# A change to a kernel

A Trainium2 kernel in Tile for eight cores. Each change is traced through the code before it is run; then its result is given, and at the end why.

## The inputs

From the reference program:

~~~python
D_MODEL = 1024
BATCH = 1
SEQ = 2048
DEPTH = 2
N_MIXERS = 3
BLOCK = 128
NORM_EPS = 1e-6
SB_HEADS = 16
SB_HEAD_DIM = 64
SB_WIDTH = SB_HEADS * SB_HEAD_DIM
MLA_HEADS = 8
MLA_NOPE_DIM = 128
MLA_ROPE_DIM = 64
MLA_QK_DIM = MLA_NOPE_DIM + MLA_ROPE_DIM
MLA_V_DIM = 128
MLA_Q_RANK = 256
MLA_KV_RANK = 128
MLA_WIDTH = MLA_HEADS * MLA_V_DIM
ROPE_THETA = 10000.0
SWA_HEADS = 16
SWA_KV_HEADS = 4
SWA_GROUP = SWA_HEADS // SWA_KV_HEADS
SWA_HEAD_DIM = 64
SWA_WINDOW = 128
SWA_WIDTH = SWA_HEADS * SWA_HEAD_DIM
kernel_name = 'hybrid_sb_mla_swa_gated_trunk'
_drawn_inputs = setup_float32
def setup_float32(seed: int = 0) -> dict:
    key = jax.random.key(0)
    ks = jax.random.split(key, 24)
    sb_in = 4 * SB_WIDTH
    mla_in = MLA_Q_RANK + MLA_KV_RANK + MLA_ROPE_DIM + MLA_WIDTH
    swa_in = SWA_WIDTH + 2 * SWA_KV_HEADS * SWA_HEAD_DIM + SWA_WIDTH
    return {
        'x': jax.random.normal(ks[0], (BATCH, SEQ, D_MODEL), jnp.float32),
        'l0_norm': _gain(ks[1], D_MODEL),
        'l0_w_in': _dense(ks[2], D_MODEL, sb_in),
        'l0_w_out': _dense(ks[3], SB_WIDTH, D_MODEL),
        'l1_norm': _gain(ks[4], D_MODEL),
        'l1_w_in': _dense(ks[5], D_MODEL, mla_in),
        'l1_q_a_norm': _gain(ks[6], MLA_Q_RANK),
        'l1_w_uq': _dense(ks[7], MLA_Q_RANK, MLA_HEADS * MLA_QK_DIM),
        'l1_kv_a_norm': _gain(ks[8], MLA_KV_RANK),
        'l1_w_ukv': _dense(ks[9], MLA_KV_RANK, MLA_HEADS * (MLA_NOPE_DIM + MLA_V_DIM)),
        'l1_q_head_norm': _gain(ks[10], MLA_QK_DIM),
        'l1_k_head_norm': _gain(ks[11], MLA_QK_DIM),
        'l1_w_out': _dense(ks[12], MLA_WIDTH, D_MODEL),
        'l2_norm': _gain(ks[13], D_MODEL),
        'l2_w_in': _dense(ks[14], D_MODEL, swa_in),
        'l2_q_head_norm': _gain(ks[15], SWA_HEAD_DIM),
        'l2_k_head_norm': _gain(ks[16], SWA_HEAD_DIM),
        'l2_sinks': 0.5 * jax.random.normal(ks[17], (SWA_HEADS,), jnp.float32),
        'l2_w_out': _dense(ks[18], SWA_WIDTH, D_MODEL),
        'l3_norm': _gain(ks[19], D_MODEL),
        'l3_w_in': _dense(ks[20], D_MODEL, sb_in),
        'l3_w_out': _dense(ks[21], SB_WIDTH, D_MODEL),
    }
def setup_float32(seed=0):
    import zlib
    import numpy as np
    out = dict(_drawn_inputs(seed))
    spreads = {}
    factors = {'l0_norm': 4.636,
     'l1_norm': 8.0,
     'l1_q_a_norm': 8.0,
     'l1_kv_a_norm': 8.0,
     'l1_q_head_norm': 8.0,
     'l1_k_head_norm': 8.0}
    for name, (base, spread) in spreads.items():
        noise = np.random.default_rng([zlib.crc32(name.encode()), seed]).standard_normal(out[name].shape)
        drawn = base * np.exp(spread * noise) if base else spread * noise
        out[name] = __import__('jax').numpy.asarray(drawn.astype(out[name].dtype))
    for name, factor in factors.items():
        out[name] = (out[name] * factor).astype(out[name].dtype)
    return out
def setup_inputs():
    return {k: jnp.asarray(v).astype(jnp.bfloat16) for k, v in setup_float32(0).items()}
~~~

## The kernel

This version passes the check below.

~~~python
import math
import numpy as np
import ml_dtypes
import concourse.bass as bass
from concourse import mybir
AF = mybir.ActivationFunctionType
OP = mybir.AluOpType
AX = mybir.AxisListType
BF = mybir.dt.bfloat16
F16 = mybir.dt.float16
F32 = mybir.dt.float32
I32 = mybir.dt.int32
GROUPS = [list(range(8))]
S = 2048
D = 1024
EPS = 1e-6
CORES = ("core_a", "core_b", "hbm")
def input_shard_spec():
    return {
        "l1_w_uq": (None, CORES),
        "l1_w_ukv": (None, CORES),
    }
class _Off:
    def __init__(self, t, lo):
        self.t, self.lo = t, lo
    def __getitem__(self, idx):
        a, b, c = idx
        return self.t[a, b, c.start - self.lo:c.stop - self.lo]
def _consts():
    ident = np.eye(128, dtype=np.float32)
    i = np.arange(128)
    tri = np.where(i[:, None] > i[None, :], -1.0, 0.0).astype(np.float32)
    neg8 = np.full((128, 128), -1.0, np.float32)
    ones = np.ones((128, 128), np.float32)
    sel = np.zeros((128, 128), np.float32)
    sel[:64] = 1.0
    fold = np.tile(np.eye(64, dtype=np.float32), (2, 2))
    c = np.concatenate([ident, tri, neg8, ones, sel, fold], axis=1)
    half = 32
    inv = (10000.0 ** (-np.arange(half, dtype=np.float32) / half)).astype(np.float32)
    ang = inv[:, None] * np.arange(S, dtype=np.float32)[None, :]
    cos, sin = np.cos(ang), np.sin(ang)
    cs = np.concatenate([cos, cos, -sin, sin], axis=0).astype(np.float32)
    causal = np.where(i[None, :] <= i[:, None], 0.0, -1.0e9).astype(np.float32)
    dif = np.eye(128, dtype=np.float32) - np.eye(128, k=-1, dtype=np.float32)
    nxt = np.zeros((128, 128), np.float32)
    nxt[0, 127] = -1.0
    upper = np.triu(np.ones((128, 128), np.float32), 1)
    return np.concatenate([c, causal, dif, nxt, upper], axis=1).astype(ml_dtypes.bfloat16), cs
class _Fill:
    def __init__(self):
        self.gens = []
    def add(self, *gens):
        self.gens.extend(gens)
    def step(self, n=1):
        while n and self.gens:
            try:
                next(self.gens[0])
                n -= 1
            except StopIteration:
                self.gens.pop(0)
    def drain(self):
        self.step(10 ** 9)
def take(g, n):
    for _ in range(n):
        next(g, None)
        yield
def _space(n):
    for _ in range(n):
        yield
def kernel(tc, ins, outs):
    nc = tc.nc
    x = ins["x"]
    out = outs[0]
    c_np, cs_np = _consts()
    c_dram = nc.inline_tensor(c_np)
    cs_dram = nc.inline_tensor(cs_np)
    csh_dram = nc.inline_tensor(cs_np.astype(np.float16))
    pid = nc.sync.partition_id()
    with tc.sbuf_pool(name="cst", bufs=1) as cst, \
         tc.sbuf_pool(name="wp", bufs=1) as wp, \
         tc.sbuf_pool(name="act", bufs=1) as act, \
         tc.sbuf_pool(name="wk", bufs=2) as wk, \
         tc.sbuf_pool(name="lp", bufs=13) as lp, \
         tc.psum_pool(name="pz", bufs=2) as pz, \
         tc.psum_pool(name="pm", bufs=2) as pm, \
         tc.psum_pool(name="po", bufs=2) as po, \
         tc.manual_schedule():
        warm = cst.tile([128, 2], F32, name="warm")
        nc.vector.memset(warm[:], 0.0)
        nc.scalar.activation(warm[:, 0:1], warm[:, 1:2], AF.Softplus)
        xn = []
        for a in range(2):
            t = act.tile([128, D], BF, name=f"xn{a}")
            for b in range(2):
                nc.sync.dma_start(out=t[b * 64:(b + 1) * 64, :], in_=x[0, bass.ds(pid * 64 + (2 * a + b) * 512, 64), :])
            xn.append(t)
        g0 = cst.tile([128, 8], BF, name="g0")
        nc.sync.dma_start(g0[:], ins["l0_norm"][:].rearrange("(k p) -> p k", p=128))
        cb = cst.tile([128, 10 * 128], BF, name="cb")
        nc.sync.dma_start(cb[:], c_dram[:, :])
        ident, tri, ones, sel, fold = (cb[:, 0:128], cb[:, 128:256], cb[:, 384:512], cb[:, 512:640], cb[:, 640:768])
        causal = cb[:, 768:896]
        dif = cb[:, 896:1024]
        nxt = cb[:, 1024:1152]
        upper = cb[:, 1152:1280]
        w0 = wp.tile([128, 8, 512], BF, name="w0", tag="w0")
        def load_w0(js):
            for j in js:
                nc.sync.dma_start(
                    out=w0[:, :, j * 128:(j + 1) * 128],
                    in_=ins["l0_w_in"][:, bass.ds(pid * 128 + j * 1024, 128)].rearrange("(k p) f -> p k f", p=128))
        load_w0((0,))
        identf = cst.tile([128, 128], F32, name="identf")
        rmask = cst.tile([128, 8, 16], F32, name="rmask")
        nc.gpsimd.memset(rmask[:], 1.0)
        nc.gpsimd.memset(rmask[:, :, 0:1], 0.0)
        c64 = cst.tile([128, 1], F16, name="c64")
        nc.vector.memset(c64[:], 0.5)
        onesf = cst.tile([128, 128], F32, name="onesf")
        nc.gpsimd.memset(onesf[:], 1.0)
        def rstd(dst, ssq, dim, shape, extra=1.0):
            xs = wk.tile(shape, F32, name=f"nx{len(cnt)}", tag=f"nx{shape[1]}", bufs=1)
            t = wk.tile(shape, F32, name=f"nt{len(cnt)}", tag=f"nt{shape[1]}", bufs=1)
            cnt.append(0)
            g = 1.0 / 0.375 ** 2
            nc.vector.tensor_scalar(xs[:], ssq, g / dim, g * EPS, OP.mult, OP.add)
            nc.vector.tensor_scalar(dst.bitcast(I32), xs[:].bitcast(I32), -0.5, 1597463007.0, OP.mult, OP.add)
            nc.vector.tensor_tensor(t[:], dst, dst, OP.mult)
            nc.vector.tensor_tensor(t[:], t[:], xs[:], OP.mult)
            nc.vector.scalar_tensor_tensor(t[:], t[:], -10.0 / 3.0, t[:], OP.add, OP.mult)
            nc.vector.scalar_tensor_tensor(dst, t[:], 5.0, dst, OP.add, OP.mult)
        cnt = []
        xh = [lp.tile([128, 8, 128], F16, name=f"xh{a}", tag="L") for a in range(2)]
        x01 = wp.tile([128, 2, 8, 8, 64], F16, name="x01", tag="x01")
        x23 = wp.tile([128, 2, 8, 8, 64], F16, name="x23", tag="x23")
        xc = [x01[:, 0], x01[:, 1], x23[:, 0], x23[:, 1]]
        def gather_x(c):
            with tc.collective(replica_groups=GROUPS, shared_outs=[xc[c]], sems=1) as cc:
                (r,) = cc.sems
                inc = cc.remote_dma_broadcast_einops(xc[c], xh[c // 2][:, :, (c % 2) * 64:(c % 2) * 64 + 64], remote_sem=r, repeat="R p k t -> S p R k t")
                cc.wait_inc(r, inc, acquire=[xc[c]])
        s0 = wk.tile([128, 2], F32, name="s0", tag="s0", bufs=1)
        r0 = wk.tile([128, 2], F32, name="r0", tag="r0", bufs=1)
        for a in range(2):
            junk = lp.tile([128, D], BF, name=f"junk{a}", tag="L")
            nc.scalar.activation(junk[:], xn[a][:], AF.Square, accum_out=s0[:, a:a + 1])
        for a in range(2):
            rstd(r0[:, a:a + 1], s0[:, a:a + 1], D, [128, 1])
            dh = wk.tile([128, 128], F16, name=f"dh{a}", tag="dg", bufs=6)
            dl = wk.tile([128, 128], F16, name=f"dl{a}", tag="dg", bufs=6)
            nc.vector.tensor_scalar(dh[:], ident, r0[:, a:a + 1], None, OP.mult)
            nc.vector.scalar_tensor_tensor(dl[:], ident, r0[:, a:a + 1], dh[:], OP.mult, OP.subtract)
            t = xn[a]
            for q in range(2):
                pp = pm.tile([128, 4, 128], F32, name=f"xt{a}{q}", tag="mm")
                for k in range(4):
                    kk = q * 4 + k
                    nc.tensor.matmul(pp[:, k, :], t[:, kk * 128:(kk + 1) * 128], dh[:], start=True, stop=False)
                    nc.tensor.matmul(pp[:, k, :], t[:, kk * 128:(kk + 1) * 128], dl[:], start=False, stop=True)
                qs = slice(q * 4, q * 4 + 4)
                nc.vector.tensor_tensor(xh[a][:, qs, :], pp[:], g0[:, qs].unsqueeze(2).to_broadcast([128, 4, 128]), OP.mult)
            gather_x(2 * a)
            if a == 0:
                nc.gpsimd.tensor_copy(w0[0:1, 0, 128:512:128], xh[0][0:1, 7, 0:3])
                load_w0((1, 3, 2))
            gather_x(2 * a + 1)
        qT = act.tile([128, S], F16, name="qT")
        kT = act.tile([128, S], F16, name="kT")
        sg = act.tile([128, S], F16, name="sg")
        v = act.tile([128, 16, 128], F16, name="v")
        dv = act.tile([128, 20, 128], F16, name="dv")
        v0n = act.tile([128, 128], F16, name="v0n")
        v0b = act.tile([128, 128], F32, name="v0b")
        og = act.tile([128, S], F16, name="og")
        nc.vector.memset(v0n[:], 0.0)
        mode = ["B", 0]
        def ps_tile(shape, name):
            if mode[0] == "A":
                mode[1] += 1
                if mode[1] % 3 == 0:
                    return po.tile(shape, F32, name=name, tag="o")
            return pm.tile(shape, F32, name=name, tag="mm")
        def proj0(c):
            cs = slice(c * 512, (c + 1) * 512)
            xT = xc[c]
            for n, (j, dst) in enumerate(((0, qT), (1, kT), (3, sg))):
                pp = ps_tile([128, 512], f"pj{c}{j}")
                for k in range(8):
                    nc.tensor.matmul(pp[:], w0[:, k, j * 128:(j + 1) * 128], xT[:, :, k, :], start=(k == 0), stop=(k == 7))
                    if k == 3:
                        yield
                nc.vector.tensor_copy(dst[:, cs], pp[:])
                yield
            pv = ps_tile([128, 4, 128], f"pv{c}")
            for t in range(4):
                for k in range(8):
                    for e in range(2):
                        nc.tensor.matmul(pv[e * 64:(e + 1) * 64, t, :], xT[:, t * 2 + e, k, :], w0[:, k, 256:384],
                                         start=(k == 0), stop=(k == 7), skip_group_check=True)
                if t == 1:
                    yield
            nc.vector.tensor_copy(v[:, c * 4:c * 4 + 4, :], pv[:])
            yield
            if c == 0:
                nc.vector.tensor_scalar(v0n[0:1, :], v[0:1, 0, :], -1.0, None, OP.mult)
                pb = pm.tile([128, 128], F32, name="pb", tag="mm")
                nc.tensor.matmul(pb[:], ones, v0n[:], start=True, stop=True)
                nc.vector.tensor_copy(v0b[:], pb[:])
            lo = 4 * c - 1 if c else 0
            for part in range(2 if c else 1):
                if part:
                    pd = pm.tile([128, 128], F32, name=f"pd{c}1", tag="mm")
                    blocks = [4 * c - 1]
                else:
                    pd = pm.tile([128, 4, 128], F32, name=f"pd{c}0", tag="mm")
                    blocks = range(4 * c, 4 * c + 4)
                for b in blocks:
                    dst = pd[:] if part else pd[:, b - 4 * c, :]
                    end = b == 4 * c + 3
                    nc.tensor.matmul(dst, dif, v[:, b, :], start=True, stop=end)
                    if not end:
                        nc.tensor.matmul(dst, nxt, v[:, b + 1, :], start=False, stop=True)
                if part:
                    nc.vector.tensor_copy(dv[:, c * 5 - 1, :], pd[:])
                else:
                    nc.vector.tensor_copy(dv[:, c * 5:c * 5 + 4, :], pd[:])
            yield
        L = {}
        W = {}
        A = {}
        TH = {}
        SL = {}
        OA = {}
        def phase_a(c):
            R = 4 * c + 4
            C = po.tile([128, 4, 2, 16], F32, name=f"C{c}", tag="o")
            nc.vector.memset(C[:], 0.0)
            def colsum(j):
                lt = L[c, j]
                for tb in range(max(0, j - 4 * c), 4):
                    for h in range(2):
                        nc.tensor.matmul(C[:, tb, h, R - 1 - j:R - j], lt[:, h, tb * 128:(tb + 1) * 128], ones[:, 0:1], start=True, stop=True)
            for j in range(4 * c + 3, -1, -1):
                lo = max(0, j - 4 * c) * 128
                ts = slice(c * 512 + lo, (c + 1) * 512)
                z = pz.tile([128, 2, 512], F32, name=f"za{c}_{j}", tag="z")
                for h in range(2):
                    hp = slice(h * 64, h * 64 + 64)
                    nc.tensor.matmul(z[:, h, lo:512], kT[hp, j * 128:(j + 1) * 128], qT[hp, ts], start=True, stop=True)
                if lo and c == 0:
                    lt = lp.tile([128, 2, 512], F16, name=f"L{c}_{j}", tag="L")
                elif lo:
                    lt = _Off(lp.tile([128, 2, 512 - lo], F16, name=f"L{c}_{j}", tag=f"L{lo}", bufs=1), lo)
                else:
                    lt = lp.tile([128, 2, 512], F16, name=f"L{c}_{j}", tag="L")
                nc.scalar.activation(lt[:, :, lo:512], z[:, :, lo:512], AF.Softplus, scale=0.125)
                if j >= 4 * c:
                    blk = lt[:, :, lo:lo + 128]
                    nc.gpsimd.affine_select(out=blk, in_=blk, pattern=[[0, 2], [1, 128]], compare_op=OP.is_gt, fill=0.0,
                                            base=0, channel_multiplier=-1)
                L[c, j] = lt
                if j + 2 <= 4 * c + 3:
                    colsum(j + 2)
                yield
            colsum(1)
            colsum(0)
            cum = wk.tile([128, 128], F32, name=f"cum{c}", tag="cum", bufs=2)
            nc.vector.tensor_tensor_scan(cum[:], rmask[:].rearrange("p a r -> p (a r)"), C[:].rearrange("p t h r -> p (t h r)"), 0.0,
                                         OP.mult, OP.add)
            W[c] = cum
            yield
        def phase_b(c):
            R = 4 * c + 4
            w = wk.tile([128, 4, 2, 17], F32, name=f"w{c}", tag="w", bufs=2)
            acc = wk.tile([128, 4, 2, 64], F32, name=f"acc{c}", tag="acc", bufs=2)
            ah = wk.tile([128, 4, 128], F16, name=f"ah{c}", tag="ah", bufs=2)
            A[c] = ah
            pend = []
            def setup():
                wv = w[:].rearrange("p t h r -> p (t h) r")
                nc.gpsimd.memset(wv[:, :, 0:1], 1.0)
                nc.scalar.activation(wv[:, :, 1:R + 1], W[c][:].rearrange("p (a r) -> p a r", a=8)[:, :, 0:R], AF.Exp, scale=-1.0)
                nc.vector.tensor_tensor(acc[:], v0b[:].rearrange("p (h d) -> p h d", h=2).unsqueeze(1).to_broadcast([128, 4, 2, 64]),
                                        w[:, :, :, R:R + 1].to_broadcast([128, 4, 2, 64]), OP.mult)
                nc.gpsimd.tensor_tensor(acc[:], acc[:], v[:, 4 * c:4 * c + 4, :].rearrange("p t (h d) -> p t h d", h=2), OP.add)
            def av(j, at):
                i = j - 4 * c
                lo = max(0, i)
                o = po.tile([128, 4, 2, 64], F32, name=f"o{c}_{j}", tag="o")
                jc, ji = j // 4, j % 4
                slot = jc * 5 + (3 if i == 3 else 4 if ji == 3 else ji)
                for tb in range(lo, 4):
                    for h in range(2):
                        nc.tensor.matmul(o[:, tb, h, :], at[:, h, tb * 128:(tb + 1) * 128], dv[:, slot, h * 64:(h + 1) * 64],
                                         start=True, stop=True)
                tmp = wk.tile([128, 4, 2, 64], F32, name=f"tm{c}_{j}", tag="tmp", bufs=3)
                nc.vector.tensor_tensor(tmp[:, lo:4], o[:, lo:4], w[:, lo:4, :, R - 1 - j:R - j].to_broadcast([128, 4 - lo, 2, 64]),
                                        OP.mult)
                dst = acc[:, lo:4] if j else ah[:].rearrange("p t (h d) -> p t h d", h=2)
                (nc.vector if j % 4 == 1 and c >= 2 else nc.gpsimd).tensor_tensor(dst, acc[:, lo:4], tmp[:, lo:4], OP.add)
            for j in range(4 * c + 3, -1, -1):
                i = j - 4 * c
                lo = max(0, i) * 128
                z = pz.tile([128, 2, 512], F32, name=f"zb{c}_{j}", tag="z")
                lt = L.pop((c, j))
                for h in range(2):
                    nc.tensor.matmul(z[:, h, lo:512], tri, lt[:, h, lo:512], start=True, stop=True)
                at = wk.tile([128, 2, 512], F16, name=f"at{c}_{j}", tag="at", bufs=3)
                nc.scalar.activation(at[:, :, lo:512], z[:, :, lo:512], AF.Exp)
                if i >= 0:
                    blk = at[:, :, lo:lo + 128]
                    nc.vector.tensor_tensor(blk, blk, upper.unsqueeze(1).to_broadcast([128, 2, 128]), OP.mult)
                if j == 4 * c + 2:
                    setup()
                pend.append((j, at))
                if len(pend) > 2:
                    av(*pend.pop(0))
                yield
            av(*pend.pop(0))
            th = wk.tile([128, 512], F16, name=f"th{c}", tag="th")
            nc.scalar.activation(th[:], sg[:, c * 512:(c + 1) * 512], AF.Tanh, scale=0.5)
            TH[c] = th
            yield
            av(*pend.pop(0))
        def finish_b(c):
            cs = slice(c * 512, (c + 1) * 512)
            sl = wk.tile([128, 512], F16, name=f"sl{c}", tag="sl")
            SL[c] = sl
            nc.vector.scalar_tensor_tensor(sl[:], TH[c][:], 1.0, sg[:, cs], OP.add, OP.mult)
            yield
        def finish_c(c):
            cs = slice(c * 512, (c + 1) * 512)
            sl = SL[c]
            ah = A[c]
            ot = pm.tile([128, 4, 128], F32, name=f"ot{c}", tag="mm")
            for t in range(4):
                nc.tensor.matmul(ot[:, t, :], ah[:, t, :], ident, start=True, stop=True)
            nc.vector.scalar_tensor_tensor(og[:, cs], ot[:].rearrange("p t f -> p (t f)"), 0.5, sl[:], OP.mult, OP.mult)
            OA[c] = exchange(f"oa{c}", og[:, cs].rearrange("p (s f) -> p s f", s=8), rearrange="R p S f -> S p R f",
                             shape=[128, 8, 64], bufs=2)
            yield
        def exchange(name, src, dt=F16, rearrange=None, repeat=None, shape=None, dst=None, tag=None, bufs=1):
            if dst is None:
                dst = wp.tile(shape, dt, name=name, tag=tag or "x" + name[:2], bufs=bufs)[:]
            with tc.collective(replica_groups=GROUPS, shared_outs=[dst], sems=1) as cc:
                (r,) = cc.sems
                inc = cc.remote_dma_broadcast_einops(dst, src, remote_sem=r, rearrange=rearrange, repeat=repeat)
                cc.wait_inc(r, inc, acquire=[dst])
            return dst
        wq = wp.tile([128, 2, 256], BF, name="wq")
        wkv = wp.tile([128, 256], BF, name="wkv")
        w1 = wp.tile([128, 8, 1536], BF, name="w1", tag="w1")
        wo0 = wp.tile([128, 8, D], BF, name="wo0", tag="wo")
        csk = cst.tile([128, 4, 64], F32, name="csk")
        gqa = cst.tile([128, 2], BF, name="gqa")
        gkva = cst.tile([128, 1], BF, name="gkva")
        g1 = cst.tile([128, 8], BF, name="g1")
        gn = cst.tile([128, 1], F32, name="gn")
        K = {}
        def hold(dst, srct):
            nc.gpsimd.tensor_copy(dst, srct)
        def load_small():
            uq = ins["l1_w_uq"][:, :].rearrange("(k p) f -> p k f", p=128)
            nc.sync.dma_start(out=wq[:, :, 0:192], in_=uq)
            nc.sync.dma_start(out=wq[:, :, 192:224], in_=uq[:, :, 160:192])
            nc.sync.dma_start(out=wq[:, :, 224:256], in_=uq[:, :, 128:160])
            nc.sync.dma_start(out=wkv[:], in_=ins["l1_w_ukv"][:, :])
            nc.sync.dma_start(gqa[:], ins["l1_q_a_norm"][:].rearrange("(k p) -> p k", p=128))
            nc.sync.dma_start(gkva[:], ins["l1_kv_a_norm"][:].rearrange("(k p) -> p k", p=128))
            nc.sync.dma_start(g1[:], ins["l1_norm"][:].rearrange("(k p) -> p k", p=128))
            nc.sync.dma_start(identf[:], id_dram[:, :])
            for c in range(4):
                nc.sync.dma_start(csk[:, c, :], cs_dram[:, bass.ds(pid * 64 + c * 512, 64)])
            rope_parts = [(128, 192), (160, 192), (128, 160)]
            for name, src_name, parts in (("gqn", "l1_q_head_norm", [(0, 128)]), ("gkn", "l1_k_head_norm", [(0, 128)]),
                                          ("gqr", "l1_q_head_norm", rope_parts), ("gkr", "l1_k_head_norm", rope_parts)):
                t = cst.tile([128, 1], BF, name=name)
                p = 0
                for a, b in parts:
                    nc.sync.dma_start(t[p:p + b - a, :], ins[src_name][a:b].unsqueeze(1))
                    p += b - a
                K[name] = t
        def convert_small():
            for name in ("gqn", "gkn", "gqr", "gkr"):
                t32 = cst.tile([128, 1], F32, name=name + "f")
                nc.gpsimd.tensor_copy(t32[:], K[name][:])
                K[name] = t32
            nc.gpsimd.tensor_tensor(gn[:], K["gqn"][:], K["gkn"][:], OP.mult)
            nc.gpsimd.tensor_scalar(csk[:], csk[:], K["gkr"][:, 0:1], None, OP.mult)
            nc.gpsimd.tensor_tensor(gn[:], K["gqn"][:], K["gkn"][:], OP.mult)
        def load_wo(dst, name):
            for q in range(4):
                nc.sync.dma_start(out=dst[:, 2 * q:2 * q + 2, :],
                                  in_=ins[name][256 * q:256 * q + 256, :].rearrange("(k p) f -> p k f", p=128))
        def load_w1():
            wi = ins["l1_w_in"][:, :].rearrange("(k p) f -> p k f", p=128)
            nc.sync.dma_start(out=w1[:, :, 0:448], in_=wi[:, :, 0:448])
            nc.sync.dma_start(out=w1[:, :, 448:480], in_=wi[:, :, 416:448])
            nc.sync.dma_start(out=w1[:, :, 480:512], in_=wi[:, :, 384:416])
            for q in range(4):
                nc.sync.dma_start(out=w1[:, :, 512 + 256 * q:768 + 256 * q], in_=wi[:, :, 448 + 256 * q:704 + 256 * q])
        gm = og
        X = {}
        G = {}
        def late_tiles():
            nonlocal x1, vm, qn, qr, kn, kr
            t = wp.tile([128, 4096], F16, name="late", tag="w0")
            x1 = t[:, 0:2048].rearrange("p (c m t) -> p c m t", c=4, m=8)
            vm = t[:, 2048:4096].rearrange("p (b f) -> p b f", b=16)
            t = wp.tile([128, 4, 2048], F16, name="qk", tag="x23")
            qn, qr, kn, kr = (t[:, i] for i in range(4))
        x1 = vm = qn = qr = kn = kr = None
        def mla_in(c):
            oa = OA[c]
            a, e = c // 2, c % 2
            tail = c == 3
            sq = wk.tile([128, 8, 64], BF, name=f"sq1{c}", tag="sq1", bufs=1)
            x1g = wk.tile([128, 8, 64], F16, name=f"x1g{c}", tag="x1g", bufs=2)
            pp = ps_tile([128, 8, 64], f"op{c}")
            for m in range(8):
                nc.tensor.matmul(pp[:, m, :], xn[a][:, m * 128:(m + 1) * 128], ident[:, e * 64:e * 64 + 64], start=True, stop=False)
                for k in range(8):
                    nc.tensor.matmul(pp[:, m, :], wo0[:, k, m * 128:(m + 1) * 128], oa[:, k, :], start=False, stop=(k == 7))
                if m == 3:
                    yield
            nc.vector.tensor_tensor(x1g[:], pp[:], g1[:].unsqueeze(2).to_broadcast([128, 8, 64]), OP.mult)
            nc.scalar.activation(sq[:], pp[:], AF.Square)
            (nc.scalar.copy if tail else nc.vector.tensor_copy)(x1[:, c], pp[:])
            yield
            r1 = wk.tile([128, 64], F32, name=f"r1{c}", tag="r1", bufs=2)
            pay = wk.tile([128, 5, 64], F16, name=f"pay{c}", tag="pay", bufs=1)
            gt = wk.tile([128, 8, 64], F16, name=f"gt{c}", tag="gt", bufs=3)
            pl = ps_tile([128, 4, 64], f"pl{c}")
            for m in range(4):
                for k in range(8):
                    nc.tensor.matmul(pl[:, m, :], w1[:, k, m * 128:(m + 1) * 128], x1g[:, k, :], start=(k == 0), stop=(k == 7))
            yield
            ps = ps_tile([128, 64], f"ssq1{c}")
            for k in range(8):
                nc.tensor.matmul(ps[:], ones, sq[:, k, :], start=(k == 0), stop=(k == 7))
            rstd(r1[:], ps[:], D, [128, 64])
            lat = wk.tile([128, 4, 64], F32, name=f"lat{c}", tag="lat", bufs=1)
            nc.vector.tensor_tensor(lat[:], pl[:], r1[:].unsqueeze(1).to_broadcast([128, 4, 64]), OP.mult)
            sq2 = wk.tile([128, 4, 64], BF, name=f"sq2{c}", tag="sq2", bufs=1)
            nc.vector.tensor_tensor(sq2[:], lat[:], lat[:], OP.mult)
            kc = wk.tile([128, 64], F16, name=f"kc{c}", tag="kc", bufs=1)
            nc.vector.tensor_tensor(kc[:], lat[:, 3, :], csk[:, c, :], OP.mult)
            pg = ps_tile([128, 8, 64], f"pg{c}")
            def gates(ms):
                for m in ms:
                    for k in range(8):
                        nc.tensor.matmul(pg[:, m, :], w1[:, k, 512 + m * 128:512 + (m + 1) * 128], x1g[:, k, :],
                                         start=(k == 0), stop=(k == 7))
            gates(range(4))
            yield
            gates(range(4, 8))
            if not tail:
                nc.vector.tensor_tensor(gt[:], pg[:], r1[:].unsqueeze(1).to_broadcast([128, 8, 64]), OP.mult)
            yield
            ps2 = ps_tile([128, 4, 64], f"ssq2{c}")
            nc.tensor.matmul(ps2[:, 0, :], ones, sq2[:, 0, :], start=True, stop=False)
            nc.tensor.matmul(ps2[:, 0, :], ones, sq2[:, 1, :], start=False, stop=True)
            nc.tensor.matmul(ps2[:, 1, :], ones, sq2[:, 2, :], start=True, stop=False)
            nc.tensor.matmul(ps2[:, 1, :], ones, sq2[:, 2, :], start=False, stop=True)
            nc.tensor.matmul(ps2[:, 2, :], sel, sq2[:, 3, :], start=True, stop=True)
            nc.tensor.matmul(ps2[:, 3, :], fold, kc[:], start=True, stop=True)
            r2 = wk.tile([128, 128], F32, name=f"r2{c}", tag="r2", bufs=1)
            nc.vector.tensor_scalar(pay[:, 4, :], ps2[:, 2, :], 1.0 / 64, None, OP.mult)
            nc.vector.tensor_copy(pay[:, 3, :], ps2[:, 3, :])
            rstd(r2[:], ps2[:, 0:2, :].rearrange("p a b -> p (a b)"), 256, [128, 128])
            for m in range(2):
                nc.vector.scalar_tensor_tensor(pay[:, m, :], lat[:, m, :], gqa[:, m:m + 1], r2[:, 0:64], OP.mult, OP.mult)
            nc.vector.scalar_tensor_tensor(pay[:, 2, :], lat[:, 2, :], gkva[:, 0:1], r2[:, 64:128], OP.mult, OP.mult)
            X[c] = exchange(f"la{c}", pay[:], repeat="R p f t -> S p R f t", shape=[128, 8, 5, 64], bufs=2)
            if tail:
                nc.vector.tensor_tensor(gt[:], pg[:], r1[:].unsqueeze(1).to_broadcast([128, 8, 64]), OP.mult)
            G[c] = gt
            yield
        def mla_gate(c):
            gt = G[c]
            tt = wk.tile([128, 8, 64], F16, name=f"tt{c}", tag="tt", bufs=1)
            nc.scalar.activation(tt[:], gt[:], AF.Tanh, scale=0.5)
            nc.vector.scalar_tensor_tensor(gt[:], tt[:], 1.0, gt[:], OP.add, OP.mult)
            G[c] = exchange(f"ga{c}", gt[:], rearrange="R p S f -> S p R f", shape=[128, 8, 64], bufs=4)
            yield
        sc = 1.0 / math.sqrt(192.0)
        rqc = act.tile([128, 16], F32, name="rqc")
        CSQ = {}
        def up_ps(c, shape, name):
            if c < 3:
                return ps_tile(shape, name)
            return pz.tile(shape, F32, name=name, tag="z")
        def load_csq(c):
            CSQ[c] = wk.tile([128, 512], F32, name=f"csq{c}", tag="csq", bufs=1)
            nc.sync.dma_start(CSQ[c][:], cs_dram[:, c * 512:(c + 1) * 512])
        def mla_up(c):
            la = X[c]
            tail = c == 3
            cs = slice(c * 512, (c + 1) * 512)
            csq = CSQ.pop(c)
            kv = wk.tile([128, 2, 8, 64], F16, name=f"kv{c}", tag="kv", bufs=1)
            (nc.vector if tail else nc.gpsimd).tensor_copy(kv[:, 0], la[:, :, 2, :])
            (nc.vector if tail else nc.gpsimd).tensor_copy(kv[:, 1], la[:, :, 4, :])
            kvl, pe = (kv[:, i].rearrange("p r t -> p (r t)") for i in range(2))
            pn = up_ps(c, [128, 512], f"pn{c}")
            for k in range(2):
                nc.tensor.matmul(pn[:], wq[:, k, 0:128], la[:, :, k, :], start=(k == 0), stop=(k == 1))
            s1 = wk.tile([128, 512], BF, name=f"s1{c}", tag="th")
            nc.scalar.activation(s1[:], pn[:], AF.Square)
            nc.scalar.activation(qn[:, cs], pn[:], AF.Copy, scale=gn[:, 0:1])
            pr = up_ps(c, [128, 512], f"pr{c}")
            for k in range(2):
                nc.tensor.matmul(pr[:], wq[:, k, 128:256], la[:, :, k, :], start=(k == 0), stop=(k == 1))
            s2 = wk.tile([128, 512], BF, name=f"s2{c}", tag="sl")
            nc.scalar.activation(s2[:], pr[:], AF.Square)
            nc.vector.scalar_tensor_tensor(qr[:, cs], pr[:], K["gqr"][:, 0:1], csq[:], OP.mult, OP.mult)
            if c < 3:
                load_csq(c + 1)
            yield
            pk = up_ps(c, [128, 512], f"pkn{c}")
            nc.tensor.matmul(pk[:], wkv[:, 0:128], la[:, :, 2, :], start=True, stop=True)
            s3 = wk.tile([128, 512], BF, name=f"s3{c}", tag="th")
            nc.scalar.activation(s3[:], pk[:], AF.Square)
            kt = wk.tile([128, 512], F32, name=f"kt{c}", tag="tmp", bufs=3)
            (nc.vector.tensor_copy if c == 1 else nc.scalar.copy)(kt[:], pk[:])
            yield
            ps = up_ps(c, [128, 8], f"psq{c}")
            for t in range(4):
                ts = slice(t * 128, (t + 1) * 128)
                nc.tensor.matmul(ps[:, t:t + 1], s1[:, ts], ones[:, 0:1], start=True, stop=False)
                nc.tensor.matmul(ps[:, t:t + 1], s2[:, ts], sel[:, 0:1], start=False, stop=True)
                nc.tensor.matmul(ps[:, 4 + t:5 + t], s3[:, ts], ones[:, 0:1], start=True, stop=False)
                nc.tensor.matmul(ps[:, 4 + t:5 + t], pe[:, ts], c64[:], start=False, stop=True)
            rr = wk.tile([128, 8], F32, name=f"rr{c}", tag="rr")
            rstd(rr[:], ps[:], 192, [128, 8])
            dgs = []
            for t in range(4):
                dgk = wk.tile([128, 128], F32, name=f"dgk{c}{t}", tag="dgk", bufs=4)
                nc.vector.tensor_scalar(dgk[:], identf[:], rr[:, 4 + t:5 + t], None, OP.mult)
                dgs.append(dgk)
            nc.vector.tensor_scalar(rqc[:, c * 4:c * 4 + 4], rr[:, 0:4], sc, None, OP.mult)
            pv = up_ps(c, [128, 4, 128], f"pvm{c}")
            for t in range(4):
                nc.tensor.matmul(pv[:, t, :], kvl[:, t * 128:(t + 1) * 128], wkv[:, 128:256], start=True, stop=True)
            (nc.scalar.copy if tail else nc.vector.tensor_copy)(vm[:, c * 4:c * 4 + 4, :], pv[:])
            yield
            yield
            prk = up_ps(c, [128, 512], f"prk{c}")
            for t in range(4):
                nc.tensor.matmul(prk[:, t * 128:(t + 1) * 128], onesf[:], dgs[t][:], start=True, stop=True)
            nc.vector.tensor_tensor(kn[:, cs], kt[:], prk[:], OP.mult)
            nc.vector.tensor_tensor(kr[:, cs].rearrange("p (a b) -> p a b", a=8), la[:, :, 3, :],
                                    prk[:].rearrange("p (a b) -> p a b", a=8), OP.mult)
            yield
        P = {}
        def attn_s(tb, u):
            n = (tb + 1) * 128
            ts = slice(tb * 128, (tb + 1) * 128)
            w = min(1024, n - u * 1024)
            if u == 0:
                P[tb] = (wk.tile([128, 2], F32, name=f"nm{tb}", tag="nm", bufs=12), wk.tile([128, 2], F32, name=f"sm{tb}", tag="sm", bufs=12), [])
            nm, sm, p = P[tb]
            if n <= 512:
                z = pm.tile([128, 512], F32, name=f"s{tb}_{u}", tag="mm")
            else:
                z = pz.tile([128, 1024], F32, name=f"s{tb}_{u}", tag="z")
            for b in range(0, w, 512):
                e = min(512, w - b)
                ks = slice(u * 1024 + b, u * 1024 + b + e)
                last = u * 1024 + b + e == n
                nc.tensor.matmul(z[:, b:b + e], qn[:, ts], kn[:, ks], start=True, stop=False)
                nc.tensor.matmul(z[:, b:b + e], qr[:, ts], kr[:, ks], start=False, stop=not last)
                if last:
                    nc.tensor.matmul(z[:, b + e - 128:b + e], ident, causal, start=False, stop=True)
            mx = wk.tile([128, 1], F32, name=f"mx{tb}{u}", tag="mx")
            nc.vector.reduce_max(mx[:], z[:, 0:w], axis=AX.X)
            nc.vector.tensor_scalar(nm[:, u:u + 1], mx[:], rqc[:, tb:tb + 1], -1.0, OP.mult, OP.mult)
            pu = lp.tile([128, 1024], F16, name=f"p{tb}_{u}", tag="L")
            p.append(pu)
            nc.scalar.activation(pu[:, 0:w], z[:, 0:w], AF.Exp, bias=nm[:, u:u + 1], scale=rqc[:, tb:tb + 1],
                                 accum_out=sm[:, u:u + 1])
        def attn_n1(tb):
            nm, sm, p = P[tb]
            dg = []
            f = nn = None
            if len(p) == 2:
                nn = wk.tile([128, 1], F32, name=f"nn{tb}", tag="nn", bufs=10)
                nc.vector.tensor_tensor(nn[:], nm[:, 0:1], nm[:, 1:2], OP.min)
                f = wk.tile([128, 2], F32, name=f"f{tb}", tag="f", bufs=10)
            P[tb] = (nm, sm, p, dg, f, nn)
        def attn_n2(tb):
            nm, sm, p, dg, f, nn = P[tb]
            if f is not None:
                nc.scalar.activation(f[:], nm[:], AF.Exp, bias=nn[:, 0:1], scale=-1.0)
        def attn_n3(tb):
            nm, sm, p, dg, f, nn = P[tb]
            dg.extend(wk.tile([128, 128], F16, name=f"dg{tb}{u}", tag="dg", bufs=6) for u in range(len(p)))
            rs = wk.tile([128, 2], F32, name=f"rs{tb}", tag="rs", bufs=4)
            if f is not None:
                nc.vector.tensor_tensor(sm[:], sm[:], f[:], OP.mult)
                nc.vector.tensor_tensor(rs[:, 0:1], sm[:, 0:1], sm[:, 1:2], OP.add)
                nc.vector.reciprocal(rs[:, 0:1], rs[:, 0:1])
                for u in range(2):
                    nc.vector.tensor_scalar(dg[u][:], ident, f[:, u:u + 1], rs[:, 0:1], OP.mult, OP.mult)
            else:
                nc.vector.reciprocal(rs[:, 0:1], sm[:, 0:1])
                nc.vector.tensor_scalar(dg[0][:], ident, rs[:, 0:1], None, OP.mult)
        O = {}
        def attn_t(tb, u):
            p, dg = P[tb][2:4]
            nb = min(8, tb + 1 - 8 * u)
            pt = lp.tile([128, 8, 128], F16, name=f"pt{tb}_{u}", tag="L")
            for b0 in range(0, nb, 4):
                b1 = min(nb, b0 + 4)
                pp = pm.tile([128, 4, 128], F32, name=f"tp{tb}_{u}{b0}", tag="mm")
                for b in range(b0, b1):
                    nc.tensor.matmul(pp[:, b - b0, :], p[u][:, b * 128:(b + 1) * 128], dg[u][:], start=True, stop=True)
                (nc.scalar.copy if b0 == 0 else nc.vector.tensor_copy)(pt[:, b0:b1, :], pp[:, 0:b1 - b0, :])
            O[tb, u] = pt
        def attn_o(tb, u):
            pt = O.pop((tb, u))
            nb = min(8, tb + 1 - 8 * u)
            if u == 0:
                O[tb] = po.tile([128, 128], F32, name=f"om{tb}", tag="o")
            o = O[tb]
            last = u == tb // 8
            for b in range(nb):
                nc.tensor.matmul(o[:], vm[:, 8 * u + b, :], pt[:, b, :], start=(u == 0 and b == 0), stop=(last and b == nb - 1))
            if last:
                ts = slice(tb * 128, (tb + 1) * 128)
                nc.vector.scalar_tensor_tensor(gm[:, ts], o[:], 0.5, G[tb // 4][:].rearrange("p r t -> p (r t)")[:, (tb % 4) * 128:(tb % 4 + 1) * 128], OP.mult, OP.mult)
        def units_of(tbs):
            return [(tb, u) for tb in tbs for u in range(tb // 8 + 1)]
        def attn_first(tbs):
            prev = None
            for tb, u in units_of(tbs):
                if prev is not None:
                    attn_n2(prev)
                    prev = None
                attn_s(tb, u)
                if u == tb // 8:
                    attn_n1(tb)
                    prev = tb
                yield
            attn_n2(prev)
        def attn_second(tbs):
            us = units_of(tbs)
            n = len(us)
            for k in range(n + 2):
                if k < n and us[k][1] == 0:
                    attn_n3(us[k][0])
                if 1 <= k <= n:
                    attn_t(*us[k - 1])
                if k >= 2:
                    attn_o(*us[k - 2])
                yield
        def attn(tbs, lag=4):
            a, b = attn_first(tbs), attn_second(tbs)
            n = len(units_of(tbs))
            for k in range(n + lag + 2):
                if k >= lag - 1:
                    next(b, None)
                if k <= n:
                    next(a, None)
                yield
        def mla_out(c):
            ob = exchange(f"ob{c}", gm[:, c * 512:(c + 1) * 512].rearrange("p (s f) -> p s f", s=8),
                          rearrange="R p S f -> S p R f", shape=[128, 8, 64], tag="xoa", bufs=2)
            yield
            if c % 2 == 0:
                YB[0] = wp.tile([128, 2, 8, 512], BF, name=f"yb{c}", tag=("wo", "w1")[c // 2])
            pp = po.tile([128, 512], F32, name=f"fo{c}", tag="o")
            for m in range(4):
                for n in range(2):
                    nc.tensor.matmul(pp[n * 64:n * 64 + 64, m * 128:(m + 1) * 128], x1[:, c, n * 4 + m, :], ident,
                                     start=(m == 0), stop=False, skip_group_check=True)
            yield
            for k in range(8):
                for n in range(2):
                    nc.tensor.matmul(pp[n * 64:n * 64 + 64, :], ob[:, k, :], wo1[:, k, n * 512:(n + 1) * 512],
                                     start=False, stop=(k == 7), skip_group_check=True)
                if k == 3:
                    yield
            y = wk.tile([128, 512], BF, name=f"y{c}", tag="ah", bufs=2)
            nc.vector.tensor_copy(y[:], pp[:])
            ya = exchange(f"ya{c}", y[:], dt=BF, repeat="R p f -> S p R f", dst=YB[0][:, c % 2])
            for n in range(2):
                nc.sync.dma_start(out=out[0, c * 512:(c + 1) * 512, n * 512:(n + 1) * 512].rearrange("(r t) f -> t r f", r=8),
                                  in_=ya[n * 64:n * 64 + 64])
            yield
        YB = [None]
        id_dram = nc.inline_tensor(np.eye(128, dtype=np.float32))
        F = _Fill()
        def main(gen, n):
            for _ in gen:
                F.step(n)
        def step(g, n=1):
            for _ in range(n):
                next(g, None)
        p0, p1, p2, p3 = (proj0(c) for c in range(4))
        step(p0, 8)
        mode[0] = "A"
        F.add(p0, p1)
        main(phase_a(0), 2)
        F.drain()
        hold(wq[0:1, 0, 0:1], x23[0:1, 1, 0, 0, 0:1])
        load_small()
        hold(wo0[0:1, :, 0:1], x23[0:1, 1, 0, 0, 0:8].unsqueeze(2))
        load_wo(wo0, "l0_w_out")
        hold(w1[0:1, 0, 0:1536:256], x23[0:1, 1, 0, 0, 0:6])
        load_w1()
        wo1 = wp.tile([128, 8, D], BF, name="wo1", tag="x01")
        load_wo(wo1, "l1_w_out")
        F.add(p2)
        main(phase_a(1), 1)
        convert_small()
        mode[0] = "B"
        F.add(take(p3, 5))
        main(phase_b(0), 1)
        F.drain()
        F.add(finish_b(0), take(p3, 1), finish_c(0))
        main(phase_b(1), 1)
        F.drain()
        mode[0] = "A"
        load_csq(0)
        step(p3, 1)
        F.add(finish_b(1), p3)
        def after_p3():
            late_tiles()
            yield
        F.add(finish_c(1), after_p3(), _space(1), mla_in(0))
        main(phase_a(2), 1)
        mode[0] = "B"
        u0, i1 = mla_up(0), mla_in(1)
        F.add(mla_gate(0), take(i1, 5), take(u0, 2), i1, u0)
        main(phase_b(2), 1)
        F.drain()
        mode[0] = "A"
        F.add(finish_b(2), mla_up(1), finish_c(2), _space(1), mla_in(2))
        main(phase_a(3), 1)
        mode[0] = "B"
        a0 = attn(range(4))
        F.add(mla_gate(1), mla_gate(2), take(a0, 3), mla_up(2), a0)
        main(phase_b(3), 1)
        F.drain()
        mode[0] = "A"
        m3, u3, o0, o1, o2, o3 = mla_in(3), mla_up(3), mla_out(0), mla_out(1), mla_out(2), mla_out(3)
        s1, t1 = attn_first(range(4, 12)), attn_second(range(4, 12))
        step(o0)
        step(s1, 2)
        F.add(finish_b(3), finish_c(3))
        F.drain()
        step(s1, 3)
        for _ in m3:
            step(s1)
            step(t1)
        F.add(mla_gate(3))
        F.drain()
        step(s1, 1)
        step(o0)
        step(s1, 9)
        step(t1, 1)
        step(o0)
        step(t1, 1)
        step(u3)
        step(t1, 2)
        step(o1)
        step(o0, 9)
        step(u3)
        step(t1, 2)
        step(u3)
        step(o1)
        step(t1, 1)
        step(o1)
        step(u3, 3)
        att = attn((15, 14, 13, 12))
        step(t1, 1)
        step(att, 1)
        step(t1, 1)
        step(o1, 9)
        step(att, 1)
        step(t1, 9)
        step(o2)
        step(att, 3)
        step(o2, 9)
        step(att, 99)
        step(o3, 9)
~~~

## The check

Each version is built for the chip and then run in the instruction-level simulator with its race detector on. The run must end, and the outputs must be finite and agree with the reference within bounds. A version can fail by a data race, a semaphore race, a deadlock, NaN or inf, wrong values, a read of memory that it has not written, or a refusal by the build. The simulator fills memory that was never written with NaN and refuses most reads of bytes that still belong to an earlier tile. Tile gives a tile its slot at its first write; tiles of one tag take their slots in the order in which the code first writes them, while other ready work may be reordered; a deadlock over slots is found when the kernel is built. The race detector takes semaphore waits and drains, with what follows from them, as order. Queue order serves between TensorE's matmuls and transposes, except in the row-tile case below; on another engine it does not order a compute instruction's write after an earlier compute instruction's read, whatever the distance. It also counts as data races, when nothing orders them, two engines on one PSUM bank and 32-partition quadrant, reads included; two matmuls from different row tiles of one tiling mode into one bank and quadrant; and two Pool instructions in which different Q7 cores both read or both write the same 16 partitions, the cores being counted from each operand's start partition. A wait on an engine's compute instruction covers its earlier compute instructions. Most reads of SBUF or PSUM bytes last written under another tensor's name are refused, padding included.

## Change 1, to the kernel above

~~~diff
--- before.py
+++ after.py
@@ -176,6 +176,8 @@
         nc.vector.memset(v0n[:], 0.0)
         mode = ["B", 0]
         def ps_tile(shape, name):
+            if mode[0] == "C":
+                return po.tile(shape, F32, name=name, tag="o")
             if mode[0] == "A":
                 mode[1] += 1
                 if mode[1] % 3 == 0:
@@ -298,7 +300,7 @@
                 nc.vector.tensor_tensor(tmp[:, lo:4], o[:, lo:4], w[:, lo:4, :, R - 1 - j:R - j].to_broadcast([128, 4 - lo, 2, 64]),
                                         OP.mult)
                 dst = acc[:, lo:4] if j else ah[:].rearrange("p t (h d) -> p t h d", h=2)
-                (nc.vector if j % 4 == 1 and c >= 2 else nc.gpsimd).tensor_tensor(dst, acc[:, lo:4], tmp[:, lo:4], OP.add)
+                (nc.vector if (j % 4 == 1 and c >= 2) or (c == 3 and j == 0) else nc.gpsimd).tensor_tensor(dst, acc[:, lo:4], tmp[:, lo:4], OP.add)
             for j in range(4 * c + 3, -1, -1):
                 i = j - 4 * c
                 lo = max(0, i) * 128
@@ -436,7 +438,7 @@
                 for k in range(8):
                     nc.tensor.matmul(pl[:, m, :], w1[:, k, m * 128:(m + 1) * 128], x1g[:, k, :], start=(k == 0), stop=(k == 7))
             yield
-            ps = ps_tile([128, 64], f"ssq1{c}")
+            ps = (pm.tile([128, 64], F32, name=f"ssq1{c}", tag="mm") if tail else ps_tile([128, 64], f"ssq1{c}"))
             for k in range(8):
                 nc.tensor.matmul(ps[:], ones, sq[:, k, :], start=(k == 0), stop=(k == 7))
             rstd(r1[:], ps[:], D, [128, 64])
@@ -455,8 +457,7 @@
             gates(range(4))
             yield
             gates(range(4, 8))
-            if not tail:
-                nc.vector.tensor_tensor(gt[:], pg[:], r1[:].unsqueeze(1).to_broadcast([128, 8, 64]), OP.mult)
+            nc.vector.tensor_tensor(gt[:], pg[:], r1[:].unsqueeze(1).to_broadcast([128, 8, 64]), OP.mult)
             yield
             ps2 = ps_tile([128, 4, 64], f"ssq2{c}")
             nc.tensor.matmul(ps2[:, 0, :], ones, sq2[:, 0, :], start=True, stop=False)
@@ -473,8 +474,6 @@
                 nc.vector.scalar_tensor_tensor(pay[:, m, :], lat[:, m, :], gqa[:, m:m + 1], r2[:, 0:64], OP.mult, OP.mult)
             nc.vector.scalar_tensor_tensor(pay[:, 2, :], lat[:, 2, :], gkva[:, 0:1], r2[:, 64:128], OP.mult, OP.mult)
             X[c] = exchange(f"la{c}", pay[:], repeat="R p f t -> S p R f t", shape=[128, 8, 5, 64], bufs=2)
-            if tail:
-                nc.vector.tensor_tensor(gt[:], pg[:], r1[:].unsqueeze(1).to_broadcast([128, 8, 64]), OP.mult)
             G[c] = gt
             yield
         def mla_gate(c):
@@ -554,6 +553,7 @@
                                     prk[:].rearrange("p (a b) -> p a b", a=8), OP.mult)
             yield
         P = {}
+        done = set()
         def attn_s(tb, u):
             n = (tb + 1) * 128
             ts = slice(tb * 128, (tb + 1) * 128)
@@ -591,21 +591,22 @@
             P[tb] = (nm, sm, p, dg, f, nn)
         def attn_n2(tb):
             nm, sm, p, dg, f, nn = P[tb]
-            if f is not None:
+            if f is not None and tb not in done:
+                done.add(tb)
                 nc.scalar.activation(f[:], nm[:], AF.Exp, bias=nn[:, 0:1], scale=-1.0)
         def attn_n3(tb):
+            attn_n2(tb)
             nm, sm, p, dg, f, nn = P[tb]
             dg.extend(wk.tile([128, 128], F16, name=f"dg{tb}{u}", tag="dg", bufs=6) for u in range(len(p)))
             rs = wk.tile([128, 2], F32, name=f"rs{tb}", tag="rs", bufs=4)
             if f is not None:
-                nc.vector.tensor_tensor(sm[:], sm[:], f[:], OP.mult)
-                nc.vector.tensor_tensor(rs[:, 0:1], sm[:, 0:1], sm[:, 1:2], OP.add)
+                nc.vector.scalar_tensor_tensor(sm[:], sm[:], 1.0, f[:], OP.mult, OP.mult, accum_out=rs[:, 0:1])
                 nc.vector.reciprocal(rs[:, 0:1], rs[:, 0:1])
                 for u in range(2):
-                    nc.vector.tensor_scalar(dg[u][:], ident, f[:, u:u + 1], rs[:, 0:1], OP.mult, OP.mult)
+                    nc.gpsimd.tensor_scalar(dg[u][:], ident, f[:, u:u + 1], rs[:, 0:1], OP.mult, OP.mult)
             else:
                 nc.vector.reciprocal(rs[:, 0:1], sm[:, 0:1])
-                nc.vector.tensor_scalar(dg[0][:], ident, rs[:, 0:1], None, OP.mult)
+                (nc.gpsimd if tb >= 4 else nc.vector).tensor_scalar(dg[0][:], ident, rs[:, 0:1], None, OP.mult)
         O = {}
         def attn_t(tb, u):
             p, dg = P[tb][2:4]
@@ -744,45 +745,14 @@
         F.add(mla_gate(1), mla_gate(2), take(a0, 3), mla_up(2), a0)
         main(phase_b(3), 1)
         F.drain()
-        mode[0] = "A"
+        mode[0] = "C"
         m3, u3, o0, o1, o2, o3 = mla_in(3), mla_up(3), mla_out(0), mla_out(1), mla_out(2), mla_out(3)
         s1, t1 = attn_first(range(4, 12)), attn_second(range(4, 12))
-        step(o0)
-        step(s1, 2)
-        F.add(finish_b(3), finish_c(3))
-        F.drain()
-        step(s1, 3)
-        for _ in m3:
-            step(s1)
-            step(t1)
-        F.add(mla_gate(3))
-        F.drain()
-        step(s1, 1)
-        step(o0)
-        step(s1, 9)
-        step(t1, 1)
-        step(o0)
-        step(t1, 1)
-        step(u3)
-        step(t1, 2)
-        step(o1)
-        step(o0, 9)
-        step(u3)
-        step(t1, 2)
-        step(u3)
-        step(o1)
-        step(t1, 1)
-        step(o1)
-        step(u3, 3)
         att = attn((15, 14, 13, 12))
-        step(t1, 1)
-        step(att, 1)
-        step(t1, 1)
-        step(o1, 9)
-        step(att, 1)
-        step(t1, 9)
-        step(o2)
-        step(att, 3)
-        step(o2, 9)
-        step(att, 99)
-        step(o3, 9)
+        seq = [(o0, 1), (s1, 3), (finish_b(3), 9), (finish_c(3), 9), (s1, 2),
+               (m3, 1), (t1, 1), (m3, 1), (t1, 1), (s1, 1), (m3, 1), (t1, 1), (m3, 1), (t1, 1), (m3, 1), (t1, 1), (m3, 9),
+               (mla_gate(3), 9), (s1, 2), (t1, 1), (o0, 1), (s1, 1), (o0, 9), (o1, 1), (u3, 1), (t1, 1), (u3, 1), (s1, 1), (u3, 1),
+               (t1, 1), (s1, 1), (u3, 9), (att, 1), (t1, 1), (s1, 9), (o1, 1), (att, 1), (t1, 1), (o1, 9), (att, 1), (t1, 2),
+               (att, 1), (t1, 9), (o2, 1), (att, 3), (o2, 9), (att, 99), (o3, 9)]
+        for g, n in seq:
+            step(g, n)
~~~

### Trace

1. The hunks, in order.
 - `ps_tile` gains mode "C": tag "o" of `po` (2 slots, one bank each).
 - `av`: the `c == 3 and j == 0` add into `ah` moves from GpSimd to VectorE.
 - `ssq1` of `mla_in(3)` is forced to `pm`.
 - `gt` for c=3 is written before `ps2` rather than after the `la3` exchange (two hunks).
 - `done` is added. `attn_n2` becomes once-only, and `attn_n3` calls it.
 - `sm*f` and the sum fuse into one `scalar_tensor_tensor` with `accum_out=rs[:, 0:1]`. The `dg` diagonals go to GpSimd, except for tb<4.
 - The tail is re-ordered through `seq`, with mode "C" in place of "A".

2. Mode "C" reaches only `mla_in(3)`, since `mla_up(3)` goes to `pz` through `up_ps`. Its users are `op3`, `pl3`, `pg3` and `ps2` ([128,8,64] fp32 = 2048 bytes at most, one bank). Banks total `pz` 2x2 + `pm` 2 + `po` 2 = 8, unchanged.

3. Can `attn_n3` run before `attn_n1` and unpack a 3-tuple? `s1` has 12 units: 4, 5, 6, 7, then (8,0),(8,1),...,(11,1). `t1` trip k calls `attn_n3` at k=0,1,2,3,4,6,8,10 for tb 4..11.
 - Before k=0, `s1` has made 3+2=5 units, so 4..7 are through n1.
 - k=4 needs n1(8): `(s1, 1)` after k=1 makes unit (8,1).
 - k=6 needs n1(9): `(s1, 2)` after `mla_gate(3)` makes (9,0),(9,1).
 - k=8 needs n1(10): (10,0) comes at the `(s1, 1)` after `(o0, 1)`, (10,1) between two `u3` steps.
 - k=10 needs n1(11): `(s1, 9)` finishes it.
 - In `att`, b first runs at k=3, when (15,1) is done.
 Every tuple has six entries. n2(8) is emitted inside `attn_n3(8)`, and the later call is skipped by `done`, so `f` is written once and before its reader.

4. Do the `po` tiles jam? First writes run: op3, pl3, om4, pg3, om5, om6, ps2, om7, fo0, om8, om9, fo1, om10, om11, om15 and so on.
 - `op3` opens at `m3` step 1 and is read out in step 2; `t1` k=0 and k=1 write nothing to `po`.
 - `pl3` opens in step 3, om4 takes the other slot, and `lat` reads `pl3` in step 4 before `pg3` opens.
 - `pg3` is half done when om5 comes, so both slots are held. Step 5 completes `pg3` and `gt` reads it, needing no new "o" tile. om6 follows.
 - fo0 opens and only (10,0), in `pz`, lies between it and its end.
 - om9 opens at k=8 and stays open; fo1 opens at the second `o1` step. Both slots are held. Next come `att` (15,1) in `pz`, then k=9, whose `o(9,1)` closes om9, then `(o1, 9)` closes fo1. No third tile is asked for meanwhile.
 - om10 closes at k=11, om11 at k=13, om15 at `att` k=6, before fo2. No cycle.

5. Do `pm` and `pz` jam? `ot3`, `ssq1` and each `tp` tile in `pm` are consumed within their own step. Each `u3` step consumes its `pz` tiles before yielding, as does each `attn_s`. Nothing is held.

6. Tag "L" has 13 slots. Order: p4, p5, p6, p7, p8_0, pt4, p8_1, pt5, pt6, pt7, p9_0, p9_1, pt8_0, p10_0 and so on. At the start five p tiles are live; at `t1` k=2, before releases, about seven. `att` adds a few p tiles while those of 10 and 11 drain. Even if tile n takes the place of tile n-13, p15_1 (index 21) follows pt6 (index 8), long consumed, and pt14_0 (index 32) follows pt9_1. Tag "dg" (6): k=4 holds dg7 and two of 8; k=10 holds dg10_1 and two of 11; n3(15) comes when only dg11_1 is left. `nm`/`sm` with 12 bufs: tb 15 is the 13th and replaces tb 0, finished in `a0`. `f`/`nn` have 8 uses in 10. None blocks.

7. Are data ready in the new order? `ob1` needs gm for 4..7: `o(7)` is at k=5, two entries before `(o1, 1)`. `ob2` needs 8..11: `(t1, 9)` precedes it. `ob3` follows `(att, 99)`. `att` reads `qn`, `kn`, `rqc` of chunk 3, finished by `(u3, 9)`. `s1` needs chunks 1 and 2 only. `mla_in(3)` needs `OA[3]`, set by `finish_c(3)` before it. G[3] is exchanged before any of 12..15.

8. Shared destinations: "xoa" (2 slots) goes oa2, ob0, oa3, ob1, ob2, ob3. ob0 replaces oa1, read in `mla_in(1)`; ob1 replaces oa3, read in `mla_in(3)`; ob2 replaces ob0, read by `(o0, 9)`. `YB` in "wo" follows the last `wo0` read in `m3`; the second, in "w1", follows `pg3`, and `YB[0]` is rebound only after `o1` is done. Collective order is one program on all cores.

9. The `gt` move: `r1`, from `rstd`, and the complete `pg` precede it. `gt3` takes the slot of `gt0`, which `mla_gate(0)` already sent. Non-tail chunks take this very path, and the values do not depend on place.

10. The `ah` add on VectorE: `acc` was last written by GpSimd, `tmp` by VectorE, and both start at partition 0, so the quadrant warning does not apply. Tile places the cross-engine wait, and `finish_c(3)` reads `ah` later.

11. The GpSimd diagonals: `ident`, `f`, `rs` and `dg` are all SBUF; the Trainium skill's bar on GpSimd touching PSUM is met. Both pointer scalars are fp32. Every operand starts at partition 0, so each Q7 core stays on its own partitions. The slot's earlier TensorE reads and the new reader in `attn_t` carry Tile waits.

12. The fused sum: out = (sm*1.0)*f, in place at identical addresses, with both columns of `sm` written by the Exp accumulations. Does `accum_out` add, or fold with op1? The Trainium skill's Vector page says an accumulator op is a main instruction followed by an accumulator read, and names no fold operator for this instruction. With a sum, `rs` equals the former add; with a product the normaliser would be wrong. The printed use is a plain dot product, fp32 throughout, and `rs[:, 0:1]` is written before `reciprocal` reads it. No line shows a product fold, so this stays a modest doubt.

13. Forecast: slots, tuples, data readiness and engine legality close. The riskiest new access is the pair om9/fo1 holding both `po` slots, closed by `o(9,1)` at `t1` k=9 coming before any further "o" tile. The accumulator's fold is the remaining doubt, and would show as wrong values. A pass is expected.

Verdict before the run: it passes the check (chance of passing: 86 in 100).

### Result

The version passed the check.

## Why change 1 passed

A near version read memory that it had not written, or went out of bounds:

~~~text
concourse.bass_interp.WorkerFailure: Worker process crashed during simulation: 1 (exit code 1), 2 (exit code 1), 3 (exit code 1), 4 (exit code 1), 5 (exit code 1), 6 (exit code 1), 7 (exit code 1), 8 (exit code 1)
Worker 1 raised RuntimeError: Attempt to read data for sbuf tensor f8_3197 (id: 356) accessed memory that's uninitialized
(The other workers' errors are in this exception's `raised`, and on stderr.)
~~~

From that version to this one:

~~~diff
--- before.py
+++ after.py
@@ -554,4 +554,5 @@
             yield
         P = {}
+        done = set()
         def attn_s(tb, u):
             n = (tb + 1) * 128
@@ -591,7 +592,9 @@
         def attn_n2(tb):
             nm, sm, p, dg, f, nn = P[tb]
-            if f is not None:
+            if f is not None and tb not in done:
+                done.add(tb)
                 nc.scalar.activation(f[:], nm[:], AF.Exp, bias=nn[:, 0:1], scale=-1.0)
         def attn_n3(tb):
+            attn_n2(tb)
             nm, sm, p, dg, f, nn = P[tb]
             dg.extend(wk.tile([128, 128], F16, name=f"dg{tb}{u}", tag="dg", bufs=6) for u in range(len(p)))
~~~

The place most likely to break is the use of `f` for block 8. In `attn_first`, the Exp that fills `f` for a block is issued one unit late, when the next unit starts (`attn_n2(prev)`). The new `seq` outruns that lag once.

Before the first `t1` entry, `s1` has made 3+2 = 5 units: 4, 5, 6, 7, (8,0). One more entry makes (8,1), so `attn_n1(8)` allocates `f8`, but its Exp waits for (9,0). Fifth `t1` entry, k=4: `attn_n3(8)` reads `f`. Unit (9,0) comes only at the `(s1, 2)` after `mla_gate(3)`.

The near version has the same `seq` and lacks only the `attn_n2(tb)` call and the `done` guard. It stopped on "sbuf tensor f8_3197 ... uninitialized", which is block 8's `f`. Here `attn_n3` starts with `attn_n2(tb)`, so the write precedes the read in the code, and `done` makes the later call a no-op.

Blocks 9, 10, 11 and 12 to 15 get their Exp from `attn_first` before their `attn_n3`, by recount. The rule is in the check: a version can fail by a read of memory that it has not written. This says nothing of a chip run; none is shown.

The trace in hindsight. The forecast was right. Step 3 decided it: n2(8) "is emitted inside `attn_n3(8)`".



Step 7: "two entries before `(o1, 1)`" is false; k=5 is four entries before. Its "chunks 1 and 2 only" leaves out chunk 0, whose keys in `kn` and `kr` the units of `s1` also read; they were ready long before.

Step 10: "`acc` was last written by GpSimd" is false. For c=3 the add just before it, at j=1, is on VectorE (`j % 4 == 1 and c >= 2`), so the read of `acc` follows a write by the same engine, which Tile also orders.

Step 12 left the accumulator's fold in doubt; the pass settles it for the simulator. Step 13 named the `po` pair as riskiest, though the near version failed on `f8`.

To carry over. When a change re-orders interleaved generators, check each value that one generator writes a unit late (here `f`, by `attn_n2(prev)`) against the first trip of the other that reads it, counting entries by hand.
